# Two-layer mixer with attention, gated branches and product-key expert memory

A Trainium2 kernel in raw Bass, and a series of changes to it. Each change is traced through the code, then its result is given.

For each of two layers the sync engine streams weight tiles into a four-slot ring, the scalar engine copies each tile's high half, and the pool or vector engine subtracts to get its low half. The tensor engine multiplies the halves with three high/low terms into PSUM banks, which the scalar and vector engines empty. In the memory part the tensor engine transposes the selected keys and weights into `key1T`, `key2T` and `weightT`, and `weight_hi` lies over `onehot2[:, 1, 0]`. For 64 sets of four tokens the vector engine builds one-hot rows in double buffers, the scalar engine scales two rows of each set in `weighted`, and the tensor engine forms outer products in `bank_g`, which `side` and `add_side` sum into `gates_t`. Counting semaphores with thresholds scaled by the layer `l` order the engines.

## The inputs

The reference program's inputs, by name, type and shape:

~~~text
x: float32 [1, 256, 1024]
rel_bias: float32 [32, 8]
final_gain: float32 [1024]
attn_norm_gain: float32 [2, 1024]
w_in: float32 [2, 1024, 5376]
b_gate: float32 [2, 3072]
attn_sinks: float32 [2, 8]
w_pool: float32 [2, 4, 128, 128]
pool_scale: float32 [2, 512]
gmlp_v_gain: float32 [2, 512]
w_spatial: float32 [2, 4, 128, 128]
b_spatial: float32 [2, 4, 128]
w_branch_a: float32 [2, 512, 1024]
w_branch_b: float32 [2, 512, 1024]
w_branch_c: float32 [2, 512, 1024]
w_out: float32 [2, 1024, 1024]
ffn_norm_gain: float32 [2, 1024]
peer_w_query: float32 [2, 1024, 2048]
peer_sub_keys1: float32 [2, 128, 128]
peer_sub_keys2: float32 [2, 128, 128]
peer_expert_u: float32 [2, 16384, 1024]
peer_expert_v: float32 [2, 16384, 1024]
~~~

## The kernel

This version passes the check below. Parts that the changes do not touch are left out, as marked.

~~~python
from contextlib import ExitStack
import numpy as np
import concourse.bass as bass
from concourse import mybir
F32 = mybir.dt.float32
F32R = mybir.dt.float32r
U32 = mybir.dt.uint32
ALU = mybir.AluOpType
ACT = mybir.ActivationFunctionType
AX = mybir.AxisListType
P = 128
D = 1024
KD = D // P
S = 256
TT = S // P
DEPTH = 2
HEADS, HD = 8, 64
QC = HEADS * HD // P
WINDOW = 128
BUCKETS, MAX_DIST = 32, 128
GROUPS = 4
POOL_WINDOWS = (2, 4, 8, 16)
PAD = 16
BR = 3
PH, TOPK, NK = 8, 16, 128
HALF_N = 512
EPS = 1e-6
NEG = -1e30
LOW = -3e38
TILE = 1024
RING = 4
FOUR = 4
SETS = S // FOUR
T_PARAM = 0
T_Q = T_PARAM + 2
T_K = T_Q + QC
T_V = T_K + 1
T_PZ = T_V + 1
T_GU = T_PZ + GROUPS
T_GV = T_GU + GROUPS
T_MIX = T_GV + 4
MIX_HALF = BR * 6
T_WO = T_MIX + 2 * MIX_HALF
T_WQ = T_WO + 8
T_PU = T_WQ + 2 * PH
PARKED = 44
HELD = 64
TAIL = 4
BESIDE = HELD + TAIL
EARLY = PARKED + BESIDE
T_HU = T_PU + PARKED
T_TU = T_HU + HELD
T_PV = T_TU + TAIL
T_MU = T_PV + EARLY
NT = T_PU + 2 * NK
assert T_PU % RING == 0 and PARKED % RING == 0 and HELD % RING == 0 and NK % RING == 0 and TAIL == RING == 4
MAIN = NK - EARLY
EXP_AT = 8
SEL_AT = 2
assert SETS == HELD
HIS = NT - 2
LOP = T_PV + MAIN
LOV = NK
TERMS = ((0, 0), (0, 1), (1, 0))
C_SK = 0
C_WPOOL = C_SK + 2 * NK
C_WSP = C_WPOOL + GROUPS * P
C_AGAIN = C_WSP + GROUPS * P
C_FGAIN = C_AGAIN + KD
C_BGATE = C_FGAIN + KD
C_PSCALE = C_BGATE + BR * KD
C_VGAIN = C_PSCALE + GROUPS
C_SINK = C_VGAIN + GROUPS
C_BSP = C_SINK + HEADS
C_END = C_BSP + GROUPS * P
assert C_END <= 2 * TILE
K_ID = 0
K_IOTA = K_ID + P
K_CINV = K_IOTA + P
K_TRIL = K_CINV + GROUPS * S
K_OH = K_TRIL + P
NDIST = 2 * P + P - 1
K_END = K_OH + NDIST
PLAN = (
# ... lines 85 to 90 left out
WO_ORDER = [(hf, 2 * half + kq) for half in range(2) for hf in range(2) for kq in range(2)]
NG = len(PLAN)
NBANK = 8
NGV = sum(who == "V" for _, who in PLAN)
NGA = NG - NGV
NCHAIN = 59
NSCAL = 14
def taken_before(group):
    return (sum(who == "V" for _, who in PLAN[:group]), sum(who == "A" for _, who in PLAN[:group]))
def bank_of(group):
    late = first("h2T")
    return group % NBANK if group < late else 4 + (group - late) % 4
def last_in_bank(group):
    if group >= first("h2T"):
        return group - 4 if group - 4 >= first("h2T") else None
    return group - NBANK if group >= NBANK else None
def first(name):
    return [n for n, _ in PLAN].index(name)
def program(nc, x_in, stream, consts_in, rel_in, fgain_in, out):
    ctx = ExitStack()
    with ctx:
        def sb(name, shape, dt=F32):
            return ctx.enter_context(nc.sbuf_tensor(name, shape, dt))
        def sem(name):
            return ctx.enter_context(nc.semaphore(name))
# ... lines 116 to 132 left out
        def part(*shape, dt=F32, at=None):
            n = int(np.prod(shape))
            a = used[0] if at is None else at
            if at is None:
                used[0] += n
            v = area[:, a:a + n]
            if dt != F32:
                v = v.bitcast(dt)
            if len(shape) == 1:
                return v
            names = [f"a{i}" for i in range(len(shape))]
            return v.rearrange(f"p ({' '.join(names)}) -> p {' '.join(names)}", **dict(zip(names[1:], shape[1:])))
        def halves_part(name, *shape):
            a = used[0]
            used[0] = a + 2 * int(np.prod(shape))
            return nc.alloc_sbuf_tensor_at(name, [P, 2, *shape], F32R, offset=area_base + 4 * a)
# ... lines 149 to 195 left out
        x_home = nc.dram_tensor("x_home", (P, TT, D), F32).ap()
        onehot1 = coef[:, :, :, :].rearrange("p k a t -> p (k a t)").rearrange("p (b u k) -> p b u k", b=2, u=FOUR)
        onehot2 = nc.alloc_sbuf_tensor_at("onehot2", [P, 2, FOUR, 2, NK], F32R, offset=x_base)
        weight_hi = onehot2[:, 1, 0].rearrange("p h k -> p (h k)")
        relw_home = nc.alloc_sbuf_tensor_at("rel_rows", [P, NK], F32, offset=coef_base)
        bank = [ctx.enter_context(nc.psum_tensor(f"bank{i}", [P, HALF_N], F32)) for i in range(NBANK)]
        acc = bank[0:4]
        bank_u = bank[6:8]
        bank_g = bank[2:6]
        key1T, key2T = (bank[0][:, c * S:(c + 1) * S] for c in range(2))
        weightT, weight_low = (bank[1][:, c * S:(c + 1) * S] for c in range(2))
        idf = bank[4][:, :].rearrange("p (t h c r) -> p t h c r", t=TT, h=PH, c=2)
        caf, cbf = (bank[5][:, c * S:(c + 1) * S].rearrange("p (t h r) -> p t h r", t=TT, h=PH) for c in range(2))
# ... lines 209 to 213 left out
        scratch = nc.dram_tensor("rel_scratch", (HEADS, P, NDIST), F32).ap()
        held = nc.dram_tensor("held_blocks", (EARLY, P, S), F32).ap()
# ... lines 216 to 259 left out
        sel_turned = sem("sel_turned")
        weights_hi = sem("weights_hi")
        weights_low = sem("weights_low")
        mask_ready = sem("mask_ready")
        low_ready = sem("low_ready")
        low_placed = sem("low_placed")
        side_copied = sem("side_copied")
        onehots_ready = sem("onehots_ready")
        outer_done = sem("outer_done")
        table_ready = sem("table_ready")
        act_done = sem("act_done")
        held_stored = [sem(f"held_stored{i}") for i in range(2)]
# ... lines 272 to 279 left out
        NQ = S // 2
        block = ctx.enter_context(nc.Block())
        @block.sync
        def _(sp):
# ... lines 284 to 287 left out
            def load(n, s, l):
                sp.dma_start(ring[:, s, :], stream[bass.ds(l * NT + n, 1)].rearrange("a p c -> (a p) c"))\
                    .then_inc(loaded[s], 16)
            for k in range(2):
                sp.sem_inc(held_stored[k], 16)
            for l in range(DEPTH):
# ... lines 294 to 309 left out
                def store(b, k):
                    sp.wait_ge(act_done, l * NK + b + 1)
                    sp.dma_start(held[bass.ds(b, 1)].rearrange("a p t -> (a p) t"), act[:, k, :])\
                        .then_inc(held_stored[k], 16)
                def load_behind(r, s):
                    sp.wait_ge(lo_pool, l * LOP + r * RING + (T_PU + s + 2))
                    load(r * RING + (T_PU + RING + s), s, l)
# ... lines 317 to 329 left out
                def reload(b, k):
                    sp.dma_start(act[:, k, :], held[bass.ds(b, 1)].rearrange("a p t -> (a p) t")).then_inc(held_loaded[k], 16)
                def load_v(r, s, more):
                    sp.wait_ge(lo_vector, l * LOV + r * RING + (s + 2))
                    load(r * RING + (T_PV + RING + s), s, l)
                    if more:
                        sp.wait_ge(coef_ready, l * NK + r * RING + (s + 1))
                        reload(r * RING + s, s % 2)
# ... lines 338 to 342 left out
                for s in range(RING):
                    if s in (0, 1, 3):
                        sp.wait_ge(lo_pool, l * LOP + (T_PV + 1 + (1, 2, 0, 3)[s]))
                    else:
                        sp.wait_ge(lo_vector, l * LOV + (EARLY + 2))
                    load(T_MU + RING + s, s, l)
                sp.wait_ge(outer_done, (l + 1) * NQ)
                sp.dma_start(x[:, :, :], x_home).then_inc(x_loaded, 16)
                with sp.Fori(2, 2 * MAIN // RING) as r:
                    for s in range(RING):
                        if s % 2:
                            sp.wait_ge(lo_pool, l * LOP + r * 2 + (T_PV + 1 + (s - 1) // 2))
                        else:
                            sp.wait_ge(lo_vector, l * LOV + r * 2 + (EARLY - 1 + s // 2))
                        load(r * RING + (T_MU + s), s, l)
# ... lines 358 to 376 left out
            def subtract(s):
                pool.tensor_tensor(halves[:, s, 1, :], ring[:, s, :], halves[:, s, 0, :].bitcast(F32), ALU.subtract)\
                    .then_inc(lo_pool, 1)
            def low(n, s, l):
                pool.wait_ge(hi_done, l * HIS + n - 1)
                subtract(s)
# ... lines 383 to 400 left out
        def _(a):
# ... lines 402 to 404 left out
                def squares(i):
                    wait(i)
                    hf, t = divmod(i, TT)
                    h = slice(hf * HALF_N, (hf + 1) * HALF_N)
                    a.activation(hn[:, t, h], x[:, t, h], ACT.Square, accum_out=stat[:, 6 * hf + t:6 * hf + t + 1])\
                        .then_inc(scal, 1)
# ... lines 411 to 422 left out
            for l in range(DEPTH):
                g = [0]
                next_tile = [2]
                def high(n, s):
                    a.wait_ge(loaded[s], l * (16 * NT // RING) + (n - s) * (16 // RING) + 16)
                    a.activation(halves[:, s, 0, :], ring[:, s, :], ACT.Copy).then_inc(hi_done, 1)
                def high_up_to(last):
                    while next_tile[0] <= last:
                        n = next_tile[0]
                        if n >= RING:
                            a.wait_ge(tiles_used, l * NT + (n - RING + 1))
                        high(n, n % RING)
                        next_tile[0] += 1
                def group(name):
                    while PLAN[g[0]][1] != "A":
                        g[0] += 1
                    assert PLAN[g[0]][0] == name, (PLAN[g[0]], name)
                    a.wait_ge(groups_done, l * NG + (g[0] + 1))
                    g[0] += 1
                    return bank[bank_of(g[0] - 1)]
                def high_rows(name):
                    for c in range(4):
                        n, t = divmod(c, TT)
                        a.wait_ge(taken_v, l * NGV + taken_before(first(name) + c + 1)[0])
                        a.activation(hT[:, 0, 4 * n:4 * n + 4, t * P:(t + 1) * P], turned[:, c], ACT.Copy)\
                            .then_inc(hi_rows, 1)
                roots(l * NSCAL, lambda i: a.wait_ge(x_ready, l * 4 + (i + 1)))
                for n in range(2):
                    a.wait_ge(loaded[n], l * (16 * NT // RING) + 16)
                    a.activation(par[:, n * TILE:(n + 1) * TILE], ring[:, n, :], ACT.Copy).then_inc(scal, 1)
                a.wait_ge(scal, l * NSCAL + 7)
                a.sem_inc(params_ready, 1)
                high_up_to(RING - 1)
                high_rows("h1T")
                for n in range(2):
                    high_up_to(T_Q + 2 * n + 1 + 3)
                    b = group("q")
                    a.activation(qT[:, 2 * n:2 * n + 2, :], b[:, :].rearrange("p (c t) -> p c t", c=2), ACT.Copy)\
                        .then_inc(taken_a, 1)
                high_up_to(T_V + 3)
                b = group("kv")
                a.activation(kT, b[:, 0:S], ACT.Copy)
                a.activation(v_tok, b[:, S:].rearrange("p (t c) -> p t c", t=TT), ACT.Copy).then_inc(taken_a, 1)
                for blk, lg in ((0, lg0), (1, lg1)):
                    high_up_to(T_GU + 2 * blk)
# ... lines 468 to 489 left out
                for n in range(2):
                    b = group("pT0")
                    a.activation(pT0[:, 4 * n:4 * n + 4, :], b[:, :].rearrange("p (c t) -> p c t", c=4), ACT.Copy)\
                        .then_inc(taken_a, 1)
                for n in range(4):
                    b = group("pT1")
                    a.activation(pT1[:, 4 * n:4 * n + 4, :], b[:, :].rearrange("p (c t) -> p c t", c=4), ACT.Copy)\
                        .then_inc(taken_a, 1)
                for c in range(QC):
                    b = group("attn")
                    a.activation(attnT[0:HD, c, :], b[0:HD, 0:S], ACT.Copy)
                    a.activation(attnT[HD:P, c, :], b[HD:P, S:], ACT.Copy).then_inc(taken_a, 1)
                for hf in range(2):
                    for br in range(BR):
# ... lines 504 to 511 left out
                                                 ACT.Sigmoid, bias=par[:, col:col + 1])
                            i.then_inc(taken_a, 1)
                high_up_to(T_WO + 7 + 3)
                roots(l * NSCAL + 9, lambda i: a.wait_ge(taken_v, l * NGV + taken_before(first("wo") + i + 1)[0]))
                a.dma_start(x_home, x[:, :, :]).then_inc(x_saved, 16)
                high_rows("h2T")
                for h in range(PH):
                    high_up_to(T_WQ + 2 * h + 1 + 3)
                    b = group("qq")
                    a.activation(qqT[:, h], b[:, :].rearrange("p (c t) -> p c t", c=2), ACT.Copy).then_inc(taken_a, 1)
                for n in range(8):
                    b = group("score")
                    a.activation(row[:, n // 4, 2 * (n % 4):2 * (n % 4) + 2].rearrange("p h c k -> p (h c k)"),
                                 b[:, :], ACT.Copy).then_inc(taken_a, 1)
                def gelu(k):
                    a.activation(act[:, k, :], bank_u[k][:, 0:S], ACT.Gelu_apprx_tanh).then_inc(act_done, 1)
                def park(r, s):
                    a.wait_ge(tiles_used, l * NT + r * RING + (T_PU + s + 1))
                    a.wait_ge(held_stored[s % 2], l * (8 * (EARLY - 2)) + r * (8 * RING) + 16 * (s // 2 + 1))
                    gelu(s % 2)
                high_up_to(T_PU + RING - 1)
                a.activation(stat[:, 13:14], one, ACT.Gelu_apprx_tanh)
                def turn(r, s):
                    a.wait_ge(tiles_used, l * NT + r * RING + (T_PU + s + 1))
                    high(r * RING + (T_PU + RING + s), s)
                    park(r, s)
                with a.Fori(0, EXP_AT) as r:
                    for s in range(RING):
                        turn(r, s)
                a.wait_ge(shifted_ready, l + 1)
                a.activation(sel[:, 2], sel[:, 2], ACT.Exp).then_inc(gexp_ready, 1)
                a.activation(stat[:, 13:14], one, ACT.Gelu_apprx_tanh)
                with a.Fori(EXP_AT, PARKED // RING - 1) as r:
                    for s in range(RING):
                        turn(r, s)
                for s in range(RING):
                    if s == SEL_AT:
                        a.wait_ge(sel_turned, l + 1)
                        a.wait_ge(x_saved, l * 16 + 16)
                        a.activation(weight[:, :, :], weightT.rearrange("p (n u) -> p n u", u=FOUR)[:, :, 2:], ACT.Copy)
                        a.activation(weight_hi, weightT, ACT.Copy).then_inc(weights_hi, 1)
                    turn(PARKED // RING - 1, s)
                def hold(i):
                    a.wait_ge(tiles_used, l * NT + (T_HU + i + 1))
                    high(T_HU + RING + i, i % RING)
                    a.wait_ge(held_stored[i % 2], l * (8 * (EARLY - 2)) + (8 * PARKED + 16 * (i // 2 + 1)))
                    gelu(i % 2)
                def weighted(n):
                    a.wait_ge(low_placed, l * SETS + n + 1)
                    for u in range(2, FOUR):
                        rows = onehot2[:, n % 2, u, 0, :]
                        i = a.activation(rows, rows.bitcast(F32), ACT.Copy, scale=weight[:, n, u - 2:u - 1])
                    i.then_inc(onehots_ready, 1)
                def side(q):
                    a.wait_ge(outer_done, l * NQ + q + 1)
                    a.activation(gates_t[:, :, 2 * q:2 * q + 2],
                                 bank_g[q % 4][:, :].rearrange("p (t h e) -> p h e t", t=2, h=2)[:, 0], ACT.Copy)\
                        .then_inc(side_copied, 1)
                a.wait_ge(weights_hi, l + 1)
                weighted(0)
                for n in range(SETS):
                    if n >= 1:
                        side(2 * n - 2)
                        side(2 * n - 1)
                    if n + 1 < SETS:
                        weighted(n + 1)
                    hold(n)
                side(NQ - 2)
                side(NQ - 1)
                for i in range(TAIL):
                    hold(HELD + i)
                with a.Fori(0, EARLY // RING) as r:
                    for s in range(RING):
                        a.wait_ge(tiles_used, l * NT + r * RING + (T_PV + s + 1))
                        high(r * RING + (T_PV + RING + s), s)
                def main(p, s, block=None, last=False):
                    a.wait_ge(tiles_used, l * NT + p + (T_MU + 1))
                    if not last:
                        high(p + (T_MU + RING), s)
                    if block is not None:
                        k = 1 if s == 1 else 0
                        a.wait_ge(coef_ready, l * NK + block - 1)
                        gelu(k)
                main(0, 0, EARLY)
                with a.Fori(0, MAIN // 2 - 2) as r:
                    main(r * 4 + 1, 1, r * 2 + (EARLY + 1))
                    main(r * 4 + 2, 2)
                    main(r * 4 + 3, 3, r * 2 + (EARLY + 2))
                    main(r * 4 + 4, 0)
                end = 2 * MAIN - 7
                main(end, 1, NK - 3)
                main(end + 1, 2)
                main(end + 2, 3, NK - 2)
                main(end + 4, 1, NK - 1, last=True)
            roots(NSCAL * DEPTH, lambda i: a.wait_ge(x_ready, 4 * DEPTH + (i + 1)))
        @block.vector
        def _(v):
            v.memset(stat[:, 12:13], 1.0)
# ... lines 610 to 615 left out
            for l in range(DEPTH):
                links = [1]
                def link(ins):
                    links[0] += 1
                    ins.then_inc(chain, 1)
                    v.wait_ge(chain, l * NCHAIN + links[0])
                g = [0]
                def group(name):
                    while PLAN[g[0]][1] != "V":
                        g[0] += 1
                    assert PLAN[g[0]][0] == name, (PLAN[g[0]], name)
                    v.wait_ge(groups_done, l * NG + (g[0] + 1))
                    g[0] += 1
                    return bank[bank_of(g[0] - 1)]
                def halve(halves, full):
                    link(v.tensor_copy(halves[0], full))
                    return v.tensor_tensor(halves[1], full, halves[0].bitcast(F32), ALU.subtract)
                def transposed(name, col):
                    for n in range(2):
# ... lines 635 to 640 left out
                        for t in range(TT):
                            v.wait_ge(hi_rows, l * 8 + (0 if name == "h1T" else 4) + 2 * n + t + 1)
                            hi, lo = (hT[:, c, 4 * n:4 * n + 4, t * P:(t + 1) * P] for c in range(2))
                            i = v.tensor_tensor(lo, turned[:, 2 * n + t], hi.bitcast(F32), ALU.subtract)
                        i.then_inc(scaled, 1)
                def rstd(n, at, to):
                    v.wait_ge(root_ready, l * 3 + n)
                    v.reciprocal(stat[:, to:to + 2], stat[:, at:at + 2]).then_inc(rstd_ready, 1)
                    v.wait_ge(rstd_ready, l * 3 + n)
                def diagonals():
                    for t in range(TT):
                        i = v.tensor_scalar(diag[:, t, :], ident, stat[:, 4 + t:5 + t], None, ALU.mult)
                    i.then_inc(diag_ready, 1)
# ... lines 654 to 658 left out
                for blk, lg, per in ((0, lg0, 4), (1, lg1, 2)):
                    for n in range(HEADS // per):
                        b = group(f"lg{blk}")
                        i = v.scalar_tensor_tensor(
                            lg[:, per * n:per * n + per, :], b[:, :].rearrange("p (h s) -> p h s", h=per), HD ** -0.5,
                            bias[:, per * n:per * n + per, (1 - blk) * P:], ALU.mult, ALU.add)
                        i.then_inc(taken_v, 1)
                    v.wait_ge(taken_v, l * NGV + (6 if blk == 0 else 10))
                    o = blk * 32
                    link(v.tensor_reduce(small[:, o:o + 8], lg, AX.X, ALU.max))
                    link(v.tensor_tensor(small[:, o:o + 8], small[:, o:o + 8], par[:, C_SINK:C_SINK + 8], ALU.max))
                    link(v.tensor_scalar(small[:, o:o + 8], small[:, o:o + 8], -1.0, None, ALU.mult))
                    v.tensor_tensor(small[:, o + 8:o + 16], small[:, o:o + 8], par[:, C_SINK:C_SINK + 8], ALU.add)\
                        .then_inc(max_ready, 1)
                v.wait_ge(maps_loaded, l * 16 + 16)
# ... lines 674 to 679 left out
                for blk, lg in ((0, lg0), (1, lg1)):
                    o = blk * 32
                    v.wait_ge(exp_ready, l * 2 + (blk + 1))
                    link(v.tensor_tensor(small[:, o + 16:o + 24], small[:, o + 16:o + 24], small[:, o + 24:o + 32], ALU.add))
                    link(v.reciprocal(small[:, o + 16:o + 24], small[:, o + 16:o + 24]))
                    v.tensor_tensor(lg, lg, small[:, o + 16:o + 24].unsqueeze(2).to_broadcast([P, HEADS, (blk + 1) * P]),
                                    ALU.mult).then_inc(probs_ready, 1)
                src = zp
                for n, w in enumerate(POOL_WINDOWS):
                    link(v.tensor_tensor(win[n][:, n:, w - 1:], src[:, n:, w - 1:],
                                         src[:, n:, w - 1 - w // 2:PAD + S - w // 2], ALU.add))
                    src = win[n]
                for n in range(GROUPS):
# ... lines 693 to 700 left out
                for n in range(2):
                    b = group("gmlp")
                    for c in range(2):
                        i = v.scalar_tensor_tensor(
                            gmT[:, 2 * n + c, :].rearrange("p (c t) -> p c t", c=2),
                            b[:, c * S:(c + 1) * S].rearrange("p (c t) -> p c t", c=2),
                            par[:, C_VGAIN + 2 * n + c:C_VGAIN + 2 * n + c + 1],
                            bsp[:, 2 * n + c, :].unsqueeze(1).to_broadcast([P, 2, P]), ALU.mult, ALU.add)
                    i.then_inc(taken_v, 1)
                for n in range(2):
# ... lines 711 to 721 left out
                for hf in range(2):
                    for br in range(BR):
                        for n in range(2):
# ... lines 725 to 729 left out
                            if br == 0:
                                v.tensor_tensor(m, s, y, ALU.mult).then_inc(taken_v, 1)
                            else:
                                tmp = zp[:, 2 * n:2 * n + 2, 0:S]
                                i = v.tensor_tensor(tmp, s, y, ALU.mult)
                                i.then_inc(taken_v, 1)
                                v.wait_ge(taken_v, l * NGV + taken_before(g[0])[0])
                                link(v.tensor_tensor(m, m, tmp, ALU.add))
                            if br == BR - 1:
                                c = slice(4 * hf + 2 * n, 4 * hf + 2 * n + 2)
                                halve((merged_h[:, 0, c], merged_h[:, 1, c]), m).then_inc(merged_ready, 1)
                for hf in range(2):
                    for t in range(TT):
                        b = group("wo")
                        xs = x[:, t, hf * HALF_N:(hf + 1) * HALF_N]
                        v.tensor_tensor(xs, xs, b[:, :], ALU.add).then_inc(taken_v, 1)
                rstd(3, 2, 4)
                diagonals()
                transposed("h2T", C_FGAIN)
                def then_search(ins):
                    links[0] += 1
                    ins.then_inc(chain, 1)
                    v.wait_ge(chain, l * NCHAIN + links[0])
                    v.memset(stat[:, 14:15], 0.0)
# ... lines 754 to 768 left out
                for t in range(TT):
                    i = v.tensor_tensor(cand[:, t], val[:, t, :, 0, :].unsqueeze(3).to_broadcast([P, PH, TOPK, TOPK]),
                                        val[:, t, :, 1, :].unsqueeze(2).to_broadcast([P, PH, TOPK, TOPK]), ALU.add)
                then_search(i)
                pairs = [(t, h) for t in range(TT) for h in range(PH)]
                for k in range(2):
                    ks = slice(8 * k, 8 * k + 8)
                    flat = [cand[:, t, h].rearrange("p a b -> p (a b)") for t, h in pairs]
                    for (t, h), f in zip(pairs, flat):
                        i = v.max(top[:, t, h, ks], f)
                    then_search(i)
                    for (t, h), f in zip(pairs, flat):
                        i = v.max_index(ci[:, t, h, ks], top[:, t, h, ks], f)
                    then_search(i)
                    if k == 0:
                        for (t, h), f in zip(pairs, flat):
                            i = v.match_replace(f, top[:, t, h, ks], f, LOW)
                        then_search(i)
                gate = sel[:, 2].rearrange("p t (h j) -> p t h j", h=PH)
                for t in range(TT):
                    i = v.tensor_tensor(gate[:, t], top[:, t], top[:, t, :, 0:1].to_broadcast([P, PH, TOPK]), ALU.subtract)
                i.then_inc(shifted_ready, 1)
                v.tensor_scalar(ca.rearrange("p t h j -> p (t h j)"), ci.rearrange("p t h j -> p (t h j)"), 4, None,
                                ALU.logical_shift_right)
                link(v.tensor_scalar(cb.rearrange("p t h j -> p (t h j)"), ci.rearrange("p t h j -> p (t h j)"), 15, None,
                                     ALU.bitwise_and))
                v.tensor_copy(caf.rearrange("p t h r -> p (t h r)"), ca.rearrange("p t h r -> p (t h r)"))
                link(v.tensor_copy(cbf.rearrange("p t h r -> p (t h r)"), cb.rearrange("p t h r -> p (t h r)")))
                for c, rank in ((0, caf), (1, cbf)):
                    for t in range(TT):
                        link(v.tensor_tensor(eq, rank[:, t].unsqueeze(3).to_broadcast([P, PH, TOPK, TOPK]),
                                             iota[:, 0:TOPK].unsqueeze(1).unsqueeze(1).to_broadcast([P, PH, TOPK, TOPK]),
                                             ALU.is_equal))
                        link(v.tensor_tensor(eq, eq, idf[:, t, :, c, :].unsqueeze(2).to_broadcast([P, PH, TOPK, TOPK]),
                                             ALU.mult))
                        link(v.tensor_reduce(sel[:, c, t].rearrange("p (h j) -> p h j", h=PH), eq, AX.X, ALU.add))
                v.wait_ge(gexp_ready, l + 1)
                gs = small[:, 0:16].rearrange("p (t h) -> p t h", t=TT)
                link(v.tensor_reduce(gs, gate, AX.X, ALU.add))
                link(v.reciprocal(gs, gs))
                for t in range(TT):
                    i = v.tensor_tensor(gate[:, t], gate[:, t], gs[:, t].unsqueeze(2).to_broadcast([P, PH, TOPK]), ALU.mult)
                i.then_inc(sel_ready, 1)
                v.wait_ge(sel_turned, l + 1)
                v.wait_ge(x_saved, l * 16 + 16)
                v.wait_ge(weights_hi, l + 1)
                v.tensor_tensor(weight_low, weightT, weight_hi.bitcast(F32), ALU.subtract).then_inc(weights_low, 1)
                v.wait_ge(weights_low, l + 1)
                def add_side(q):
                    v.wait_ge(side_copied, l * NQ + q + 1)
                    g2 = gates_t[:, :, 2 * q:2 * q + 2]
                    v.tensor_tensor(g2, g2, bank_g[q % 4][:, :].rearrange("p (t h e) -> p h e t", t=2, h=2)[:, 1], ALU.add)\
                        .then_inc(table_ready, 1)
                def onehots(n, between=None):
                    if n >= 2:
                        v.wait_ge(outer_done, l * NQ + 2 * (n - 1))
                    ts = slice(n * FOUR, (n + 1) * FOUR)
                    keys1, keys2, low_weights = (c[:, ts].unsqueeze(2).to_broadcast([P, FOUR, NK])
                                                 for c in (key1T, key2T, weight_low))
                    numbers = iota.unsqueeze(1).to_broadcast([P, FOUR, NK])
                    hi, lo = (onehot2[:, n % 2, :, c, :] for c in range(2))
                    v.tensor_tensor(hi, keys2, numbers, ALU.is_equal).then_inc(mask_ready, 1)
                    if between is not None:
                        add_side(between)
                    v.wait_ge(mask_ready, l * SETS + n + 1)
                    v.tensor_tensor(lo, hi.bitcast(F32), low_weights, ALU.mult).then_inc(low_ready, 1)
                    v.tensor_tensor(onehot1[:, n % 2], keys1, numbers, ALU.is_equal)
                    v.wait_ge(low_ready, l * SETS + n + 1)
                    v.tensor_tensor(hi[:, 0:2], hi[:, 0:2].bitcast(F32),
                                    weightT[:, n * FOUR:n * FOUR + 2].unsqueeze(2).to_broadcast([P, 2, NK]), ALU.mult)\
                        .then_inc(low_placed, 1)
                onehots(0)
                onehots(1)
                for n in range(1, SETS):
                    if n + 1 < SETS:
                        onehots(n + 1, 2 * n - 2)
                    else:
                        add_side(2 * n - 2)
                    add_side(2 * n - 1)
                add_side(NQ - 2)
                add_side(NQ - 1)
                def low(n, s):
                    v.wait_ge(hi_done, l * HIS + n - 1)
                    v.tensor_tensor(halves[:, s, 1, :], ring[:, s, :], halves[:, s, 0, :].bitcast(F32), ALU.subtract)\
                        .then_inc(lo_vector, 1)
                def gated(b, k, n, s, used_at, block=None, last=False):
                    low(n, s)
                    if block is not None and not last:
                        v.wait_ge(held_loaded[k], l * (8 * (EARLY - 2)) + (b - k) * 8)
                    else:
                        v.wait_ge(act_done, l * NK + (b if block is None else block) + 1)
                    full = act[:, k, :]
                    v.tensor_tensor(full, full, gates_t[:, bass.ds(b if block is None else block, 1), :].rearrange("p e t -> p (e t)"),
                                    ALU.mult).then_inc(product_ready, 1)
                    v.wait_ge(product_ready, l * NK + b + 1)
                    v.wait_ge(tiles_used, l * NT + used_at)
                    v.tensor_copy(coef[:, k, 0, :], full).then_inc(coef_hi, 1)
                    v.wait_ge(coef_hi, l * NK + b + 1)
                    v.tensor_tensor(coef[:, k, 1, :], full, coef[:, k, 0, :].bitcast(F32), ALU.subtract)\
                        .then_inc(coef_ready, 1)
                v.wait_ge(table_ready, (l + 1) * NQ)
                for s in range(RING):
                    gated(s, s % 2, s + T_PV, s, s + (T_PV - 1), block=(s - 2) % EARLY, last=s < 2)
                with v.Fori(1, EARLY // RING) as r:
                    for s in range(RING):
                        b = r * RING + s
                        gated(b, s % 2, b + T_PV, s, b + (T_PV - 1), block=r * RING + (s - 2))
                gated(EARLY, 0, T_MU + 2, 2, T_MU - 1)
                gated(EARLY + 1, 1, T_MU + 4, 0, T_MU)
                with v.Fori(1, MAIN // 2 - 1) as r:
                    for k in range(2):
                        gated(r * 2 + (EARLY + k), k, r * 4 + (T_MU + 2 + 2 * k), (2, 0)[k], r * 4 + (T_MU - 1 + 2 * k))
                gated(NK - 2, 0, NT - 2, 2, NT - 5)
                gated(NK - 1, 1, NT - 1, 3, NT - 3)
                v.wait_ge(x_loaded, 16 * (l + 2))
                v.wait_ge(tiles_used, l * NT + NT)
                for hf in range(2):
                    for t in range(TT):
                        xs = x[:, t, hf * HALF_N:(hf + 1) * HALF_N]
                        v.tensor_tensor(xs, xs, acc[2 * t + hf][:, :], ALU.add).then_inc(x_ready, 1)
                v.wait_ge(x_ready, l * 4 + 8)
                assert links[0] == NCHAIN + 1, links[0]
# ... lines 891 to 898 left out
        def _(pe):
# ... lines 900 to 904 left out
            for l in range(DEPTH):
                g = [0]
                def group(name):
                    assert PLAN[g[0]][0] == name, (PLAN[g[0]], name)
                    prev = last_in_bank(g[0])
                    if prev is not None:
                        tv, ta = taken_before(prev + 1)
                        if PLAN[prev][1] == "V":
                            pe.wait_ge(taken_v, l * NGV + tv)
                        else:
                            pe.wait_ge(taken_a, l * NGA + ta)
                    g[0] += 1
                    return bank[bank_of(g[0] - 1)]
                def tile(n, k):
                    pe.wait_ge(lo_pool, l * LOP + n + 2)
                    return halves[:, n % RING].rearrange("p h (k c) -> p h k c", k=k)
                def product(o, stationary, moving, begin=True, end=True):
                    for n, (a, b) in enumerate(TERMS):
                        i = pe.matmul(o, stationary[a], moving[b], start=begin and n == 0, stop=end and n == len(TERMS) - 1)
                        first_of = i if n == 0 else first_of
                    return first_of, i
                def columns(n, o, second=None):
                    w = tile(n, KD)
                    for k in range(KD):
                        if second is not None and k == KD // 2:
                            pe.wait_ge(scaled, second)
                        one, i = product(o, (w[:, 0, k], w[:, 1, k]), (hT[:, 0, k], hT[:, 1, k]), k == 0, k == KD - 1)
                        if k == 0:
                            one.then_inc(tiles_used, 1)
                    return i
                def transpose_rows(name):
                    for n in range(2):
                        for t in range(TT):
                            b = group(name)
                            for k in range(4):
                                i = pe.matmul(b[:, k * P:(k + 1) * P], x[:, t, (4 * n + k) * P:(4 * n + k + 1) * P],
                                              diag[:, t, :], start=True, stop=True)
                            i.then_inc(groups_done, 1)
# ... lines 943 to 947 left out
                for n in range(QC // 2):
                    b = group("q")
                    for c in range(2):
                        i = columns(T_Q + 2 * n + c, b[:, c * S:(c + 1) * S], l * 4 + 2 if n + c == 0 else None)
                    i.then_inc(groups_done, 1)
                b = group("kv")
# ... lines 954 to 963 left out
                for blk, per in ((0, 4), (1, 2)):
                    width = (blk + 1) * P
                    for n in range(HEADS // per):
                        b = group(f"lg{blk}")
                        for u in range(per):
                            h = per * n + u
                            rows = slice(0, HD) if h < 4 else slice(HD, P)
                            i = pe.matmul(b[:, u * width:(u + 1) * width], qT[rows, h % 4, blk * P:(blk + 1) * P],
                                          kT[rows, 0:width], start=True, stop=True)
# ... lines 973 to 1071 left out
                for h in range(PH):
                    b = group("qq")
                    for c in range(2):
                        i = columns(T_WQ + 2 * h + c, b[:, c * S:(c + 1) * S], l * 4 + 4 if h + c == 0 else None)
                    i.then_inc(groups_done, 1)
                pe.wait_ge(taken_a, l * NGA + taken_before(first("score"))[1])
# ... lines 1078 to 1085 left out
                def u_product(s, k, opens=False, chunks=range(KD)):
                    w = halves[:, s].rearrange("p h (k c) -> p h k c", k=KD)
                    for c in chunks:
                        one, i = product(bank_u[k][:, 0:S], (w[:, 0, c], w[:, 1, c]), (hT[:, 0, c], hT[:, 1, c]), c == 0,
                                         c == KD - 1)
                        if opens and c == 0:
                            one.then_inc(tiles_used, 1)
                    if chunks[-1] == KD - 1:
                        i.then_inc(tiles_used, 1)
                def v_product(b, s, k, opens=False):
                    pe.wait_ge(lo_vector, l * LOV + b + 2)
                    pe.wait_ge(coef_ready, l * NK + b + 1)
                    for t in range(TT):
                        for n, (a, e) in enumerate(TERMS):
                            for hf in range(2):
                                i = pe.matmul(acc[2 * t + hf][:, :], coef[:, k, a, t * P:(t + 1) * P],
                                              halves[:, s, e, hf * HALF_N:(hf + 1) * HALF_N], start=opens and n == 0, stop=True,
                                              skip_group_check=True)
                    i.then_inc(tiles_used, 1)
# ... lines 1105 to 1110 left out
                def parked(r, s):
                    pe.wait_ge(lo_pool, l * LOP + r * RING + (T_PU + s + 2))
                    pe.wait_ge(act_done, l * NK + r * RING + (s - 1))
                    u_product(s, s % 2)
# ... lines 1115 to 1117 left out
                for s in range(RING):
                    if s == SEL_AT:
                        pe.wait_ge(sel_ready, l + 1)
                        for t in range(TT):
                            for c, o in enumerate((key1T, key2T, weightT)):
                                i = pe.transpose(o[:, t * P:(t + 1) * P], sel[:, c, t, :], ident)
                        i.then_inc(sel_turned, 1)
                        assert g[0] == NG
                    parked(PARKED // RING - 1, s)
                def held(i):
                    pe.wait_ge(lo_pool, l * LOP + (T_HU + i + 2))
                    pe.wait_ge(act_done, l * NK + (PARKED + i - 1))
                    u_product(i % RING, i % 2)
                for n in range(SETS):
                    held(n)
                    pe.wait_ge(onehots_ready, l * SETS + n + 1)
                    for q in (2 * n, 2 * n + 1):
                        if q >= 4:
                            pe.wait_ge(table_ready, l * NQ + q - 3)
                        for u in range(2):
                            row = 2 * (q % 2) + u
                            i = pe.matmul(bank_g[q % 4][:, u * S:(u + 1) * S], onehot1[:, n % 2, row, :],
                                          onehot2[:, n % 2, row].rearrange("p h k -> p (h k)"), start=True, stop=True)
                        i.then_inc(outer_done, 1)
# ... lines 1142 to 1148 left out
                def u_main(b, s, k):
                    pe.wait_ge(lo_pool, l * LOP + b + (T_PV - EARLY + 2))
                    pe.wait_ge(act_done, l * NK + b - 1)
                    u_product(s, k)
# ... lines 1153 to 1161 left out
def shape_constants():
# ... lines 1163 to 1169 left out
    for j in range(NDIST):
# ... lines 1171 to 1173 left out
        elif dist < exact:
            b = dist
        else:
            b = min(BUCKETS - 1, exact + int(np.log(dist / exact) / np.log(MAX_DIST / exact) * (BUCKETS - exact)))
        c[b, K_OH + j] = 1.0
# ... lines 1179 to 1184 left out
    def cols(w, c0, n):
        return w[:, c0:c0 + n * P].reshape(KD, P, n, P).transpose(2, 1, 0, 3).reshape(n, P, TILE)
# ... lines 1187 to 1229 left out
def kernel(**inputs):
# ... lines 1231 to 1241 left out
    args = [nc.dram_tensor(f"in_{n}", a.shape, mybir.dt.from_np(a.dtype), kind="ExternalInput").ap()
            for n, a in arrays.items()]
    out = nc.dram_tensor("out_y", (1, S, D), F32, kind="ExternalOutput").ap()
# ... lines 1245 to 1248 left out
~~~

## The check

Each version is built for the chip and then run in the instruction-level simulator with its race detector on. The run must end, and the outputs must be finite and agree with the reference within bounds. A version can fail by a data race (a PSUM bank conflict among them), a semaphore race, a deadlock, NaN or inf, wrong values, a read of memory that it has not written, or a refusal by the build. The simulator fills memory that was never written with NaN and refuses most reads of bytes that still belong to an earlier tile.

## Change 1, to the kernel above

~~~diff
--- before.py
+++ after.py
@@ -548,8 +548,10 @@
                     if s == SEL_AT:
                         a.wait_ge(sel_turned, l + 1)
                         a.wait_ge(x_saved, l * 16 + 16)
-                        a.activation(weight[:, :, :], weightT.rearrange("p (n u) -> p n u", u=FOUR)[:, :, 2:], ACT.Copy)
                         a.activation(weight_hi, weightT, ACT.Copy).then_inc(weights_hi, 1)
+                        a.wait_ge(weights_hi, 2 * l + 1)
+                        a.activation(weight[:, :, :], weight_hi.bitcast(F32).rearrange("p (n u) -> p n u", u=FOUR)[:, :, 2:],
+                                     ACT.Copy).then_inc(weights_hi, 1)
                     turn(PARKED // RING - 1, s)
                 def hold(i):
                     a.wait_ge(tiles_used, l * NT + (T_HU + i + 1))
@@ -567,7 +569,7 @@
                     a.activation(gates_t[:, :, 2 * q:2 * q + 2],
                                  bank_g[q % 4][:, :].rearrange("p (t h e) -> p h e t", t=2, h=2)[:, 0], ACT.Copy)\
                         .then_inc(side_copied, 1)
-                a.wait_ge(weights_hi, l + 1)
+                a.wait_ge(weights_hi, 2 * l + 2)
                 weighted(0)
                 for n in range(SETS):
                     if n >= 1:
@@ -811,9 +813,11 @@
                 i.then_inc(sel_ready, 1)
                 v.wait_ge(sel_turned, l + 1)
                 v.wait_ge(x_saved, l * 16 + 16)
-                v.wait_ge(weights_hi, l + 1)
+                v.wait_ge(weights_hi, 2 * l + 2)
                 v.tensor_tensor(weight_low, weightT, weight_hi.bitcast(F32), ALU.subtract).then_inc(weights_low, 1)
-                v.wait_ge(weights_low, l + 1)
+                v.wait_ge(weights_low, 2 * l + 1)
+                v.tensor_copy(weightT, weight_hi.bitcast(F32)).then_inc(weights_low, 1)
+                v.wait_ge(weights_low, 2 * l + 2)
                 def add_side(q):
                     v.wait_ge(side_copied, l * NQ + q + 1)
                     g2 = gates_t[:, :, 2 * q:2 * q + 2]
~~~

The scalar engine now fills `weight` from `weight_hi`, the vector engine overwrites `weightT` with `weight_hi` after forming `weight_low`, and `weights_hi` and `weights_low` each advance by two per layer. Two things are to be checked: whether every wait on `weights_hi` and `weights_low` names the count that its data needs in both layers, and whether `weight_hi` stays intact inside `onehot2` until its last reader has finished.

In layer `l` the activation into `weight_hi` raises `weights_hi` to `2 * l + 1`, and the activation into `weight` raises it to `2 * l + 2`: 1 and 2, then 3 and 4. `a.wait_ge(weights_hi, 2 * l + 1)` stands between them, so `weight` is filled from a finished `weight_hi`. The vector engine's wait for `2 * l + 2` covers both. On `weights_low` the subtraction gives `2 * l + 1`, which is awaited before `tensor_copy` overwrites `weightT`, and the copy gives `2 * l + 2`, which is awaited before `onehots` reads `weightT`. Layer 0 leaves both counts at 2, below layer 1's thresholds of 3 and 4, so every wait names the right count.

`weight_hi` is `onehot2[:, 1, 0]`, elements 1024 to 1279 of 2048 per partition. Its readers are the activation into `weight`, the subtraction and the copy. `onehots(0)` writes buffer 0, elements 0 to 1023. `onehots(1)` writes over `weight_hi`, but the vector engine issues it after `weights_hi` and `weights_low` both reached `2 * l + 2`, so all three readers have finished.

Verdict: it passes the check.

Result: the version passed the check.

## Change 2, on top of change 1

~~~diff
--- before.py
+++ after.py
@@ -569,7 +569,7 @@
                     a.activation(gates_t[:, :, 2 * q:2 * q + 2],
                                  bank_g[q % 4][:, :].rearrange("p (t h e) -> p h e t", t=2, h=2)[:, 0], ACT.Copy)\
                         .then_inc(side_copied, 1)
-                a.wait_ge(weights_hi, 2 * l + 2)
+                a.wait_ge(weights_hi, l + 1)
                 weighted(0)
                 for n in range(SETS):
                     if n >= 1:
~~~

The scalar engine's wait on `weights_hi` before `weighted(0)` drops from `2 * l + 2` to `l + 1`, while the semaphore still advances by two per layer. Two things are to be checked: whether the wait on `low_placed` in `weighted` orders each read of `weight` after the activation that writes it, and whether the threshold `l + 1` can be met in each layer without a semaphore race.

`weighted(n)` opens with `a.wait_ge(low_placed, l * SETS + n + 1)` and reads `weight[:, n, u - 2:u - 1]` behind it. `low_placed` is raised by the last `tensor_tensor` of `onehots(n)`. The vector engine enters `onehots(0)` only past `v.wait_ge(weights_hi, 2 * l + 2)`, and the second increment of each layer is attached to the activation that writes `weight`. The thresholds for `n` equal to 0 are 1 in layer 0 and 65 in layer 1, so layer 0's 64 increments cannot meet the second. Each read of `weight` therefore follows its write.

`weights_hi` goes to 1 and 2 in layer 0, and to 3 and 4 in layer 1. Both increments come from the scalar engine, with `a.wait_ge(weights_hi, 2 * l + 1)` between them. That wait, for 1 and then 3, lies earlier in the same program than the lowered wait, which asks for 1 and then 2. The lowered threshold is already met in both layers. It cannot block, and no data rests on it, because `low_placed` carries the order.

Verdict: it passes the check.

Result: the version passed the check.

## Change 3, to the kernel above

~~~diff
--- before.py
+++ after.py
@@ -837,14 +837,18 @@
                     v.tensor_tensor(hi[:, 0:2], hi[:, 0:2].bitcast(F32),
                                     weightT[:, n * FOUR:n * FOUR + 2].unsqueeze(2).to_broadcast([P, 2, NK]), ALU.mult)\
                         .then_inc(low_placed, 1)
+                def add_side(q):
+                    v.wait_ge(side_copied, l * NQ + q + 1)
+                    g2 = gates_t[:, :, 2 * q:2 * q + 2]
+                    v.tensor_tensor(g2, g2, bank_g[q % 4][:, :].rearrange("p (t h e) -> p h e t", t=2, h=2)[:, 1], ALU.add)\
+                        .then_inc(table_ready, 1)
                 onehots(0)
-                onehots(1)
-                for n in range(1, SETS):
+                for n in range(SETS):
                     if n + 1 < SETS:
-                        onehots(n + 1, 2 * n - 2)
-                    else:
+                        onehots(n + 1)
+                    if n >= 1:
                         add_side(2 * n - 2)
-                    add_side(2 * n - 1)
+                        add_side(2 * n - 1)
                 add_side(NQ - 2)
                 add_side(NQ - 1)
                 def low(n, s):
~~~

The vector engine's loop now finishes all of `onehots(n + 1)` before both `add_side` calls of its turn, and `add_side` is defined a second time with the same body. Two things are to be checked: whether the waits on `outer_done`, `table_ready`, `side_copied` and `low_placed` form no cycle in the new order, and whether each `q` is still added exactly once, after its `side` copy.

Take turn `n` in layer 0, with `add_side` done through `2 * n - 3`, so `table_ready` can reach `2 * n - 2`. `onehots(n + 1)` waits for `outer_done` at `2 * n`, which means set `n - 1`. Its last `q`, `2 * n - 1`, asks `table_ready` for `2 * n - 4`, and its `onehots_ready` comes from `weighted(n - 1)`, which itself waits only for `onehots(n - 1)` and stands behind `hold(n - 3)` and the `side` copies of set `n - 3`. Then `add_side(2 * n - 2)` and `add_side(2 * n - 1)` wait for `side` copies that need set `n - 1`. Ahead of those copies the scalar engine has `weighted(n)`, fed by `onehots(n)`, and `hold(n - 1)`, fed by `held(n - 1)`, which the tensor engine issues before set `n - 1`. Every wait points at work earlier in the order, so there is no cycle.

`NQ` is 128. Turns 1 to 63 add `q` from 0 to 125, and the two closing calls add 126 and 127. `onehots` is called without `between`, so it adds none. Each `add_side(q)` waits for `side_copied` at `l * NQ + q + 1`, which `side(q)` raises, and `table_ready` gains exactly the 128 awaited.

Verdict: it passes the check.

Result: the version passed the check.

## Change 4, to the kernel above

~~~diff
--- before.py
+++ after.py
@@ -567,7 +567,7 @@
                     a.activation(gates_t[:, :, 2 * q:2 * q + 2],
                                  bank_g[q % 4][:, :].rearrange("p (t h e) -> p h e t", t=2, h=2)[:, 0], ACT.Copy)\
                         .then_inc(side_copied, 1)
-                a.wait_ge(weights_hi, l + 1)
+                a.wait_ge(weights_hi, 2 * l + 2)
                 weighted(0)
                 for n in range(SETS):
                     if n >= 1:
~~~

The scalar engine's wait on `weights_hi` before `weighted(0)` is raised from `l + 1` to `2 * l + 2`, with no other line changed. Two things are to be checked: whether the reads of `weight` in `weighted` follow the activation that writes it, and whether the increments of `weights_hi` issued up to that point bring it to `2 * l + 2` in each layer.

In the scalar engine's program the activation into `weight` stands directly ahead of the activation into `weight_hi`, which carries `.then_inc(weights_hi, 1)`. The vector engine waits for `l + 1` of these before `onehots(0)`, whose last `tensor_tensor` raises `low_placed`, and `weighted(0)` waits for that. The scalar queue is strict FIFO, so the reads of `weight` are ordered after its write.

The count is what decides. The increment is issued once per layer, at `s == SEL_AT`, so in layer 0 `weights_hi` stands at 1 when the raised wait asks for 2. The next increment is layer 1's, behind this wait in the scalar engine's own program.

The rest stops in turn. `weighted(0)` never raises `onehots_ready`, so the tensor engine parks after `held(0)` asking for 1, and `outer_done` stays at 0. The vector engine passes `onehots(0)` and `onehots(1)`, then `onehots(2, 0)` parks on `outer_done` at 2. `hold(0)` issues neither its `high` nor its gelu, so `hi_done` and `act_done` stop too. No engine can supply the missing count, and the kernel deadlocks.

Verdict: it deadlocks.

Result: the version deadlocked.

~~~text
DeadlockException: Deadlock detected!
simulate(): machine quiescent with 27 timeline(s) still parked — deadlock:
  core 0 I-1549: parked on SemWait { wait: SyncWait { sync_type: semaphore, id: 144, ant_name: Some("weights_hi"), wait_mode: sem_ge_imm, wait_value: Some(2), wait_reg: None }, receive_overhead_ns: 4 }
  core 0 I-16861: parked on SemWait { wait: SyncWait { sync_type: semaphore, id: 153, ant_name: Some("act_done"), wait_mode: sem_ge_reg, wait_value: None, wait_reg: Some("SP_tmp_267") }, receive_overhead_ns: 0 }
  core 0 I-4467: parked on SemWait { wait: SyncWait { sync_type: semaphore, id: 151, ant_name: Some("outer_done"), wait_mode: sem_ge_imm, wait_value: Some(2), wait_reg: None }, receive_overhead_ns: 7 }
[cut]
~~~

## Change 5, to the kernel above

~~~diff
--- before.py
+++ after.py
@@ -567,7 +567,6 @@
                     a.activation(gates_t[:, :, 2 * q:2 * q + 2],
                                  bank_g[q % 4][:, :].rearrange("p (t h e) -> p h e t", t=2, h=2)[:, 0], ACT.Copy)\
                         .then_inc(side_copied, 1)
-                a.wait_ge(weights_hi, l + 1)
                 weighted(0)
                 for n in range(SETS):
                     if n >= 1:
~~~

The scalar engine's own wait on `weights_hi` before `weighted(0)` is removed, while the vector engine's wait on that semaphore stays. Two things are to be checked: whether the wait on `low_placed` in `weighted` orders the reads of `weight` after the activation that writes it, and whether the in-place writes to `onehot2` in `weighted` stay clear of the bytes of `weight_hi` until `weight_low` is formed.

`weighted(0)` still opens with `a.wait_ge(low_placed, l * SETS + n + 1)`, a threshold of 1 in layer 0 and 65 in layer 1. The vector engine raises `low_placed` inside `onehots(0)`, which it reaches only after `v.wait_ge(weights_hi, l + 1)`. That count is attached to the activation into `weight_hi`, and the activation into `weight` stands directly ahead of it. The Trainium skill's page "PSUM — Partial Sum Buffer" states that ScalarE's queue is strict FIFO and that engine-attached updates fire on completion. The reads of `weight` are therefore ordered after its write through `low_placed`.

Per partition, `weight_hi` covers elements 1024 to 1279 of `onehot2`. `weighted(0)` writes rows `u` 2 and 3 of buffer 0, elements 512 to 639 and 768 to 895. `weighted(1)` writes 1536 to 1663 and 1792 to 1919. None of these touches `weight_hi`. The vector engine also passes `v.wait_ge(weights_low, l + 1)`, raised by the subtraction into `weight_low`, before any `onehots` call. Each `low_placed` increment, and so each `weighted` write, comes after `weight_low` is formed.

Verdict: it passes the check.

Result: the version passed the check.
